# A change to a kernel

A Trainium2 kernel in Tile. Each change is traced through the code before it is run; then its result is given, and at the end why.

## The inputs

From the reference program:

~~~python
D_MODEL = 1024
BATCH = 1
SEQ = 1024
DEPTH = 1
N_HEADS = 8
N_KV_HEADS = 2
HEAD_DIM = 64
ATTN_WIDTH = N_HEADS * HEAD_DIM
CONV_CH = D_MODEL - ATTN_WIDTH
N_IDX_HEADS = 8
IDX_DIM = 64
TOPK_MAX = 256
CONV_K = 31
D_FF = 4 * D_MODEL
ROPE_THETA = 500000.0
Q_BLOCK = 128
EPS = 1e-6
SPLITS = (ATTN_WIDTH, N_KV_HEADS * HEAD_DIM, N_KV_HEADS * HEAD_DIM,
          N_IDX_HEADS * IDX_DIM, IDX_DIM, N_IDX_HEADS, 2 * CONV_CH)
D_IN = ATTN_WIDTH + 4 * N_KV_HEADS * HEAD_DIM // 2 + N_IDX_HEADS * IDX_DIM + IDX_DIM + N_IDX_HEADS + 2 * CONV_CH
kernel_name = "hybrid_dsa_conformer_adaln_layer"
_drawn_inputs = setup_inputs
def setup_inputs(seed: int = 0) -> dict:
    key = jax.random.key(seed)
    ks = jax.random.split(key, 20)
    f32 = jnp.float32
    nrm = lambda k, shp, s: jax.random.normal(k, shp, f32) * s
    x = jax.random.normal(ks[0], (BATCH, SEQ, D_MODEL), f32)
    c = jax.random.normal(ks[1], (BATCH, D_MODEL), f32)
    offset = jax.random.randint(ks[2], (BATCH, 1), 0, 1024, dtype=jnp.int32)
    positions = offset + jnp.arange(SEQ, dtype=jnp.int32)[None, :]
    return {
        "x": x,
        "c": c,
        "positions": positions,
        "w_ada": nrm(ks[3], (DEPTH, D_MODEL, 6 * D_MODEL), 0.5 * D_MODEL ** -0.5),
        "b_ada": nrm(ks[4], (DEPTH, 6 * D_MODEL), 0.01),
        "g_mix": 1.0 + nrm(ks[5], (DEPTH, D_MODEL), 0.02),
        "w_in": nrm(ks[6], (DEPTH, D_MODEL, D_IN), D_MODEL ** -0.5),
        "conv_w": nrm(ks[7], (DEPTH, CONV_K, CONV_CH), CONV_K ** -0.5),
        "conv_b": nrm(ks[8], (DEPTH, CONV_CH), 0.01),
        "conv_norm_g": 1.0 + nrm(ks[9], (DEPTH, CONV_CH), 0.02),
        "conv_norm_b": nrm(ks[10], (DEPTH, CONV_CH), 0.01),
        "w_out": nrm(ks[11], (DEPTH, D_MODEL, D_MODEL), D_MODEL ** -0.5),
        "g_mlp": 1.0 + nrm(ks[12], (DEPTH, D_MODEL), 0.02),
        "w_up": nrm(ks[13], (DEPTH, D_MODEL, D_FF), D_MODEL ** -0.5),
        "w_down": nrm(ks[14], (DEPTH, D_FF, D_MODEL), D_FF ** -0.5),
        "g_final": 1.0 + nrm(ks[15], (D_MODEL,), 0.02),
    }
def setup_inputs(seed=0):
    import zlib
    import numpy as np
    out = dict(_drawn_inputs(seed))
    spreads = {}
    factors = {'b_ada': 3.574,
     'g_mix': 8.0,
     'conv_b': 53.506,
     'conv_norm_g': 108.381,
     'conv_norm_b': 200.0,
     'g_mlp': 17.474,
     'g_final': 21.138}
    for name, (base, spread) in spreads.items():
        noise = np.random.default_rng([zlib.crc32(name.encode()), seed]).standard_normal(out[name].shape)
        drawn = base * np.exp(spread * noise) if base else spread * noise
        out[name] = __import__('jax').numpy.asarray(drawn.astype(out[name].dtype))
    for name, factor in factors.items():
        out[name] = (out[name] * factor).astype(out[name].dtype)
    return out
~~~

## The kernel

This version passes the check below. Parts that the changes do not touch are left out, as marked.

~~~python
from contextlib import ExitStack, contextmanager
from fractions import Fraction
import concourse.bass as bass
import concourse.tile as tile
from concourse import mybir
from concourse._compat import with_exitstack
from concourse.masks import make_identity
FT = mybir.dt.float32
FR = mybir.dt.float32r
BF = mybir.dt.bfloat16
I32 = mybir.dt.int32
U8 = mybir.dt.uint8
AF = mybir.ActivationFunctionType
OP = mybir.AluOpType
S = 1024
D = 1024
KD = D // 128
NB = S // 128
NH = 8
HD = 64
TOPK = 256
F_FF = 4096
CCH = 512
CK = 31
# ... lines 25 to 33 stand in the diff
def _part(value, bits):
    return Fraction(round(value * 2 ** bits), 2 ** bits)
C1 = _part(TWO_PI, 9)
C2 = _part(TWO_PI - C1, 21)
C3 = _part(TWO_PI - C1 - C2, 33)
# ... lines 39 to 41 left out
def layer(ctx, tc, x, c, positions, w_ada, b_ada, g_mix, w_in, conv_w, conv_b,
          conv_norm_g, conv_norm_b, w_out, g_mlp, w_up, w_down, g_final, out, dump=None):
    nc = tc.nc
    V, A, P, T, SP = nc.vector, nc.scalar, nc.gpsimd, nc.tensor, nc.sync
    x, positions = x[0], positions[0]
    w_ada, w_in, conv_w, w_out, w_up, w_down = (a[0] for a in (w_ada, w_in, conv_w, w_out, w_up, w_down))
    out = out[0]
    @contextmanager
    def prio(p):
        old = tc.cur_priority
        tc.cur_priority = p
        yield
        tc.cur_priority = old
    def dbg(name, ap):
        if dump and name in dump:
            SP.dma_start(dump[name], ap)
    const = ctx.enter_context(tc.tile_pool(name="const", bufs=1))
    wpool = ctx.enter_context(tc.tile_pool(name="wpool", bufs=1))
    big = ctx.enter_context(tc.tile_pool(name="big", bufs=1))
# ... lines 61 to 73 stand in the diff
        T.matmul(ps, ah, bh, start=first, stop=False)
        T.matmul(ps, ah, bl, start=False, stop=False)
        T.matmul(ps, al, bh, start=False, stop=last)
    def split_w(raw, n, lo_engine=None):
        hi = wpool.tile([128, 1024], FR, name="whi", bufs=4)
        lo = wpool.tile([128, 1024], FR, name="wlo", bufs=4)
        with prio(PR["feed"]):
            A.activation(hi[:, :n], raw[:, :n], AF.Copy)
            (lo_engine or P).tensor_tensor(lo[:, :n], raw[:, :n], hi[:, :n].bitcast(FT), op=OP.subtract)
        return hi, lo
    def load_w(srcs, nch, cols, lo_engine=None):
        raw = wpool.tile([128, 1024], FT, name="wraw", bufs=2)
        v = raw[:, :nch * cols].rearrange("p (k n) -> p k n", k=nch)
        o = 0
        for s, n in srcs:
            SP.dma_start(v[:, :, o:o + n], s)
            o += n
        hi, lo = split_w(raw, nch * cols, lo_engine)
        return (hi[:, :nch * cols].rearrange("p (k n) -> p k n", k=nch),
                lo[:, :nch * cols].rearrange("p (k n) -> p k n", k=nch))
    identr = const.tile([128, 128], FR, name="identr")
    ident = identr.bitcast(FT)
    ones = const.tile([128, 128], FT, name="ones")
    P.memset(ones, 1.0)
    vT = const.tile([128, 84], FT, name="vT")
    cwT = const.tile([128, 4, CK], FT, name="cwT")
# ... lines 100 to 108 left out
    cond = const.tile([128, 8], FT, name="cond")
    condb, bada, gmix, gmlp = vT[:, 0:8], vT[:, 8:56], vT[:, 56:64], vT[:, 64:72]
    convb, cng, cnb = vT[:, 72:76], vT[:, 76:80], vT[:, 80:84]
    def rsqrt(dst, ms, tmp, n):
        P.tensor_tensor(dst, ms, half_c[:, :n], op=OP.pow)
        V.tensor_tensor(tmp, ms, dst, op=OP.mult)
        V.tensor_tensor(tmp, tmp, dst, op=OP.mult)
        V.tensor_scalar(tmp, tmp, -0.5, 1.5, op0=OP.mult, op1=OP.add)
        V.tensor_tensor(dst, dst, tmp, op=OP.mult)
    q_d = dram.tile([S, 512], FT, name="q_d")
    qi_d = dram.tile([S, 512], FT, name="qi_d")
    x2_d = dram.tile([S, D], FT, name="x2_d")
    hT = {}
    with tc.tile_pool(name="start", bufs=1, reuse_waits="tile") as st:
# ... lines 123 to 159 left out
        V.tensor_scalar(mh, mh, 512.0, None, op0=OP.mult)
# ... lines 161 to 188 left out
        for g0 in (0, 4):
            col = slice(g0, g0 + 4)
            V.tensor_scalar(ms[:, col], ms[:, col], 1.0 / D, EPS, op0=OP.mult, op1=OP.add)
            rsqrt(rs[:, col], ms[:, col], tmp1[:, col], 4)
        for b in range(NB):
            V.tensor_scalar(xs[b], xs[b], rs[:, b:b + 1], None, op0=OP.mult)
            for q in range(2):
                t = tp_tile()
                for j in range(4):
                    k = 4 * q + j
                    T.transpose(t[:, j, :], xs[b][:, k * 128:(k + 1) * 128], ident)
                A.copy(xT[:, 4 * q:4 * q + 4, b * 128:(b + 1) * 128], t)
        accs = [st.tile([128, D], FT, name="acc", bufs=2) for _ in range(2)]
        for k in range(KD):
            for part in range(2):
                wa = st.tile([128, D], FT, name="wa", bufs=4)
                SP.dma_start(wa, w_ada[k * 128:(k + 1) * 128, part * D:(part + 1) * D])
                if k:
                    V.scalar_tensor_tensor(accs[part], wa, cond[:, k:k + 1], accs[part], op0=OP.mult, op1=OP.add)
                else:
                    V.tensor_scalar(accs[part], wa, cond[:, 0:1], None, op0=OP.mult)
        pa = mm_tile(16)
        for j in range(16):
            T.matmul(pa[:, j:j + 1], accs[j // 8][:, (j % 8) * 128:(j % 8 + 1) * 128], ones[:, 0:1],
                     start=True, stop=True)
        V.tensor_tensor(modT[:, 0:16], pa[:, 0:16], bada[:, 0:16], op=OP.add)
        sh1 = modT[:, 0:8]
# ... lines 216 to 222 stand in the diff
            for hf in range(2):
                hi, lo = hT[hf]
                A.activation(hi[:, k, :], xk[:, hf * 512:(hf + 1) * 512], AF.Copy)
                (V if (k + hf) % 2 == 0 else P).tensor_tensor(
                    lo[:, k, :], xk[:, hf * 512:(hf + 1) * 512], hi[:, k, :].bitcast(FT), op=OP.subtract)
        for k in range(KD):
            dbg("hT", xT[:, k, :]) if k == 0 else None
# ... lines 230 to 246 stand in the diff
            for i in range(gn):
                mm3(ps[i], hblk(g0 + i, k, 0), hblk(g0 + i, k, 1), *pieces[k], k == 0, k == KD - 1)
        for i in range(gn):
            tc.cur_priority = PR["evac"]
            kt = kk[(g0 + i) // 4][:, (g0 + i) % 4, :]
            A.copy(kt[:, 0:128], ps[i][:, 0:128])
            V.tensor_copy(vv[:, g0 + i, :], ps[i][:, 128:256])
            A.copy(kt[:, 128:192], ps[i][:, 256:320])
            V.tensor_scalar(wi[:, g0 + i, :], ps[i][:, 320:328], float(NH ** -0.5), None, op0=OP.mult)
    def rope(v3, b0, nb, heads, ta, tb_):
        n16 = v3
        n = max(nb, heads)
        cb, sb = (t[:, b0:b0 + nb, None, :].to_broadcast([128, n, 2, 8]) for t in (cs, sn))
        for dst, tab in ((ta, cb), (tb_, sb)):
            V.tensor_tensor(dst.rearrange("p h (u j) -> p h u j", u=2), n16.rearrange("p h (u j) -> p h u j", u=2),
                            tab, op=OP.mult)
        V.tensor_tensor(n16[:, :, 0:8], ta[:, :, 0:8], tb_[:, :, 8:16], op=OP.subtract)
        V.tensor_tensor(n16[:, :, 8:16], ta[:, :, 8:16], tb_[:, :, 0:8], op=OP.add)
# ... lines 265 to 272 stand in the diff
            src = kt[:, :, None, col:col + 64].to_broadcast([128, 4, 2, 64])
            nh = at.tile([128, 4, 2, 64], FR, name="nh", tag="pt", bufs=4)
            nl = at.tile([128, 4, 2, 64], FR, name="nl", tag="pt", bufs=4)
            V.tensor_copy(nh, src)
            V.tensor_tensor(nl, src, nh.bitcast(FT), op=OP.subtract)
            for n, dst in ((nh, hi), (nl, lo)):
                t = tp_tile(FR)
                for i in range(4):
                    T.transpose(t[:, i, :], n[:, i, :, :], identr)
# ... lines 282 to 289 stand in the diff
        A.activation(qs[:, :nh, 0, :], v, AF.Copy)
        V.tensor_tensor(qs[:, :nh, 1, :], v, qs[:, :nh, 0, :].bitcast(FT), op=OP.subtract)
        qT = []
        for h0 in range(0, nh, 4):
            t = tp_tile(FR)
            for i in range(4):
                T.transpose(t[:, i, :], qs[:, h0 + i, :, :], identr)
            qq = at.tile([128, 4, 128], FR, name="qT", bufs=3)
            (A.copy if h0 == 0 else V.tensor_copy)(qq, t.bitcast(FT))
            qT += [qq[:, i, :] for i in range(4)]
        return qT
    def spans(n):
# ... lines 302 to 310 stand in the diff
            else:
                V.tensor_scalar(acc, wa, cond[:, 0:1], None, op0=OP.mult)
        return acc
    def ada_row(part, dst, acc):
        SP.dma_start(dst, bcast_row(b_ada, part * D, D))
        for s in range(2):
            ps = psum.tile([128, 512], FT, name="po")
            T.matmul(ps, ones, acc[:, s * 512:(s + 1) * 512], start=True, stop=True)
            V.tensor_tensor(dst[:, s * 512:(s + 1) * 512], ps, dst[:, s * 512:(s + 1) * 512], op=OP.add)
    def ada_col(part, dst):
        acc = ada_part(part)
        ps = psum.tile([128, 8], FT, name="po")
        for k in range(KD):
            T.matmul(ps[:, k:k + 1], acc[:, k * 128:(k + 1) * 128], ones[:, 0:1], start=True, stop=True)
        V.tensor_tensor(dst, ps, bada[:, part * 8:part * 8 + 8], op=OP.add)
    sh2, a2 = modT[:, 16:24], modT[:, 24:32]
    gt1 = at.tile([128, D], FT, name="gt1")
    ada_row(2, gt1, ada_part(2))
# ... lines 329 to 337 stand in the diff
            w = []
            for k0 in (0, 4):
                h, l = load_w([(win(c0 + 256 * g, 256, k0, 4), 256)], 4, 256)
                w += [(h[:, i, :], l[:, i, :]) for i in range(4)]
            for b in blocks:
                ps = mm_tile(256)
                for k in range(KD):
                    mm3(ps, hblk(b, k, 0), hblk(b, k, 1), *w[k], k == 0, k == KD - 1)
                with prio(PR["evac"]):
                    qe = at.tile([128, 256], FT, name="qe", bufs=2)
                    A.copy(qe, ps)
                    rope(qe.rearrange("p (h d) -> p h d", d=64)[:, :, 0:16], b, 1, 4, *rtmp(4))
                    SP.dma_start(dst[b * 128:(b + 1) * 128, 256 * g:256 * g + 256], qe)
    def load_heads(src, b):
        qn = at.tile([128, 512], FT, name="qn", bufs=2)
# ... lines 353 to 359 stand in the diff
                ps = mc_tile(n)
                T.matmul(ps, qT[h], kih[:, s0:s0 + n], start=True, stop=False)
                T.matmul(ps, qT[h], kil[:, s0:s0 + n], start=False, stop=True)
                rl = at.tile([128, 512], FT, name="rl", tag="pt", bufs=4)[:, :n]
                A.activation(rl, ps, AF.Relu, scale=0.125)
                sc = score[b][:, s0:s0 + n]
                if h == 0:
                    V.tensor_scalar(sc, rl, wi[:, b, h:h + 1], None, op0=OP.mult)
                else:
                    V.scalar_tensor_tensor(sc, rl, wi[:, b, h:h + 1], sc, op0=OP.mult, op1=OP.add)
        d = score[b][:, b * 128:(b + 1) * 128]
# ... lines 371 to 412 stand in the diff
    def search(bs):
        n = len(bs)
# ... lines 415 to 421 stand in the diff
        V.tensor_scalar(bits[:, cols], flag[:, cols], -(1 << 30), None, op0=OP.bitwise_xor)
        for bit in range(30, -1, -1):
# ... lines 424 to 430 stand in the diff
                V.scalar_tensor_tensor(bits[:, col], bits[:, col], (1 << (bit - 1)) if bit else 0, flag[:, col],
# ... lines 432 to 438 stand in the diff
            V.tensor_scalar(thr, bits[:, col].bitcast(FT), -1.0, None, op0=OP.mult)
            e = at.tile([128, S], BF, name="e", tag="pt", bufs=4)[:, :L]
            count(b, thr, OP.is_gt, cnt, e)
            V.tensor_scalar(cnt[:, col], cnt[:, col], float(TOPK), 5.9604652e-08, op0=OP.is_ge, op1=OP.mult)
            V.tensor_scalar(thr2[:, col], thr, -1.0, None, op0=OP.mult)
            V.tensor_tensor(thr2[:, col], thr2[:, col], thr, op=OP.max)
            V.scalar_tensor_tensor(thr, thr2[:, col], cnt[:, col], thr, op0=OP.mult, op1=OP.add)
            count(b, thr, OP.is_gt, cnt, e)
            V.tensor_scalar(cnt[:, col], cnt[:, col], -1.0, float(TOPK), op0=OP.mult, op1=OP.add)
            r = at.tile([128, S], FT, name="r", tag="qs", bufs=1)[:, :L]
            V.tensor_scalar(e, score[b], thr, None, op0=OP.is_equal)
# ... lines 450 to 468 stand in the diff
                ps = mc_tile(n)
                T.matmul(ps, qT[h], kh[:, s0:s0 + n], start=True, stop=False)
                T.matmul(ps, qT[h], kl[:, s0:s0 + n], start=False, stop=True)
                V.tensor_tensor_reduce(sb[:, s0:s0 + n], ps, bias[b][:, s0:s0 + n], 1.0, NEG, op0=OP.add,
                                       op1=OP.max, accum_out=mx[:, i:i + 1])
            if len(sp) == 2:
                V.tensor_tensor(mx[:, 0:1], mx[:, 0:1], mx[:, 1:2], op=OP.max)
            V.tensor_scalar(mx[:, 2:3], mx[:, 0:1], -0.125, None, op0=OP.mult)
            A.activation(sb, sb, AF.Exp, bias=mx[:, 2:3], scale=0.125, accum_out=rsum[:, h:h + 1])
            for i0 in range(0, b + 1, 4):
                ni = min(4, b + 1 - i0)
                t = tp_tile()
                for i in range(ni):
                    T.transpose(t[:, i, :], sb[:, (i0 + i) * 128:(i0 + i + 1) * 128], ident)
                pt = at.tile([128, 4, 128], FT, name="pt", tag="pt", bufs=4)
                A.copy(pt[:, :ni, :], t[:, :ni, :])
                for i in range(ni):
                    T.matmul(po[:, h * 64:(h + 1) * 64], pt[:, i, :],
                             vv[:, i0 + i, 64 * (h // 4):64 * (h // 4) + 64],
                             start=(i0 + i == 0), stop=(i0 + i == b))
        rinv = at.tile([128, 8], FT, name="rinv", bufs=2)
        V.reciprocal(rinv, rsum)
        o = at.tile([128, 512], FT, name="o", tag="qn", bufs=2)
        V.tensor_tensor(o.rearrange("p (h d) -> p h d", d=64), po.rearrange("p (h d) -> p h d", d=64),
                        rinv[:, :, None].to_broadcast([128, 8, 64]), op=OP.mult)
        dbg(f"o{b}", o)
        t = tp_tile()
        for i in range(4):
            T.transpose(t[:, i, :], o[:, i * 128:(i + 1) * 128], ident)
        put(mix[b // 4], slice(0, 4), b, t)
    def put(pair, ks_, b, t):
        hi, lo = pair
        cols = slice((b % 4) * 128, (b % 4 + 1) * 128)
# ... lines 502 to 508 stand in the diff
        st6 = at.tile([128, 6], FT, name="st6", bufs=2)
        mv = at.tile([128, 4], FT, name="mv", bufs=2)
        V.bn_stats(st6, t.rearrange("p a b -> p (a b)"))
        V.bn_aggr(mv[:, 0:2], st6)
        V.tensor_scalar(mv[:, 1:2], mv[:, 1:2], EPS, None, op0=OP.add)
        rsqrt(mv[:, 2:3], mv[:, 1:2], mv[:, 3:4], 1)
        yn = at.tile([128, 4, 128], FT, name="yn", tag="qn", bufs=2)
        V.tensor_scalar(yn, t, mv[:, 0:1], mv[:, 2:3], op0=OP.subtract, op1=OP.mult)
        t = tp_tile()
        ys = at.tile([128, 4, 128], FT, name="ys", tag="pt", bufs=4)
        for j in range(4):
# ... lines 520 to 556 stand in the diff
            for k0 in (0, 4):
                h, l = load_w([(w_out[k0 * 128:(k0 + 4) * 128, n0 * 256:(n0 + 1) * 256]
                                .rearrange("(k p) n -> p k n", p=128), 256)], 4, 256)
                w += [(h[:, i, :], l[:, i, :]) for i in range(4)]
            cols = slice(n0 * 256, (n0 + 1) * 256)
            for b in range(4):
                ps = mm_tile(256)
                for k in range(KD):
                    mm3(ps, mh_[:, k, b * 128:(b + 1) * 128], ml_[:, k, b * 128:(b + 1) * 128], *w[k],
                        k == 0, k == KD - 1)
                with prio(PR["evac"]):
# ... lines 568 to 577 stand in the diff
            q4 = at.tile([128, 4], FT, name="q4", bufs=2)
            A.activation(jk, x2[b], AF.Square, accum_out=q4[:, 0:1])
# ... lines 580 to 618 stand in the diff
            h, l = load_w([(w_up[k0 * 128:(k0 + 4) * 128, f0:f0 + 256].rearrange("(k p) n -> p k n", p=128), 256)],
                          4, 256)
# ... lines 621 to 668 stand in the diff
    import numpy as _np
    import concourse.bacc as _bacc
    from concourse.bass_utils import run_bass_kernel_spmd as _run
    nc = _bacc.Bacc("TRN2", target_bir_lowering=False, num_devices=1)
# ... lines 673 to 677 left out
    args.append(nc.dram_tensor("out_0_dram", (1, S, D), FT, kind="ExternalOutput").ap())
# ... lines 679 to 682 left out
~~~

## The check

Each version is built for the chip and then run in the instruction-level simulator with its race detector on. The run must end, and the outputs must be finite and agree with the reference within bounds. A version can fail by a data race, a semaphore race, a deadlock, NaN or inf, wrong values, a read of memory that it has not written, or a refusal by the build. The simulator fills memory that was never written with NaN and refuses most reads of bytes that still belong to an earlier tile. Tile gives a tile its slot at its first write; tiles of one tag take their slots in the order in which the code first writes them, while other ready work may be reordered; a deadlock over slots is found when the kernel is built. The race detector takes semaphore waits and drains, with what follows from them, as order. Queue order serves between TensorE's matmuls and transposes, except in the row-tile case below; on another engine it does not order a compute instruction's write after an earlier compute instruction's read, whatever the distance. It also counts as data races, when nothing orders them, two engines on one PSUM bank and 32-partition quadrant, reads included; two matmuls from different row tiles of one tiling mode into one bank and quadrant; and two Pool instructions in which different Q7 cores both read or both write the same 16 partitions, the cores being counted from each operand's start partition. A wait on an engine's compute instruction covers its earlier compute instructions. Most reads of SBUF or PSUM bytes last written under another tensor's name are refused, padding included.

## Change 1, to the kernel above

~~~diff
--- before.py
+++ after.py
@@ -25,9 +25,10 @@
 EPS = 1e-6
 NEG = -3.0e38
 EXCL = -1.0e30
+G0 = 8
 PR = {"feed": 20_000, "evac": 30_000, "k": 100_000, "qi": 120_000, "ada": 130_000, "idx": 200_000,
       "small": 150_000, "sign": 210_000, "select": 220_000, "att": 300_000, "q": 400_000, "glu": 350_000,
-      "norm": 500_000, "out": 600_000, "res": 550_000, "conv": 800_000, "mlp": 1_000_000}
+      "norm": 500_000, "out": 600_000, "res": 550_000, "conv0": 340_000, "conv": 800_000, "mlp": 1_000_000}
 MAGIC = 12582912.0
 TWO_PI = Fraction(6283185307179586476925286766559005768394338798750211641949889184615632812572417997,
                   10 ** 81)
@@ -61,13 +62,13 @@
     dram = ctx.enter_context(tc.tile_pool(name="dram", bufs=1, space=bass.MemoryType.DRAM))
     psum = ctx.enter_context(tc.tile_pool(name="psum", bufs=1, space=bass.MemoryType.PSUM))
     def mm_tile(n=512):
-        return psum.tile([128, n], FT, name="mm", bufs=3)
+        return psum.tile([128, n], FT, name="mm", bufs=2)
     def mc_tile(n=512):
-        return psum.tile([128, n], FT, name="mc", bufs=2)
+        return psum.tile([128, n], FT, name="mc", bufs=3)
     def tp_tile(dt=FT):
         return psum.tile([128, 4, 128], dt, name="tp", bufs=2)
-    def half_tile():
-        return big.tile([128, 8, 512], FR, name="half", bufs=4)
+    def half_tile(slot):
+        return big.tile([128, 8, 512], FR, name="half", tag="half" + slot, bufs=1)
     def bcast_row(src, off, n):
         return bass.AP(tensor=src.tensor, offset=src.offset + off, ap=[[0, 128], [1, n]])
     def mm3(ps, ah, al, bh, bl, first, last):
@@ -216,7 +217,7 @@
         a1 = modT[:, 8:16]
         V.scalar_tensor_tensor(a1, a1, 1.0, gmix, op0=OP.add, op1=OP.mult)
         for hf in range(2):
-            hT[hf] = (half_tile(), half_tile())
+            hT[hf] = (half_tile("AC"[hf]), half_tile("BD"[hf]))
         for k in range(KD):
             xk = xT[:, k, :]
             V.tensor_scalar(xk, xk, a1[:, k:k + 1], sh1[:, k:k + 1], op0=OP.mult, op1=OP.add)
@@ -230,17 +231,19 @@
     def hblk(b, k, s):
         return hT[b // 4][s][:, k, (b % 4) * 128:(b % 4 + 1) * 128]
     att = ctx.enter_context(ExitStack())
-    at = att.enter_context(tc.tile_pool(name="att", bufs=1, reuse_waits="tile"))
+    at = att.enter_context(tc.tile_pool(name="att", bufs=1, side="right", reuse_waits="tile"))
+    early = ctx.enter_context(ExitStack())
+    el = early.enter_context(tc.tile_pool(name="early", bufs=1, side="left", reuse_waits="tile"))
     def win(c0, n, k0, nk):
         return w_in[k0 * 128:(k0 + nk) * 128, c0:c0 + n].rearrange("(k p) n -> p k n", p=128)
-    kk = [at.tile([128, 4, 192], FT, name="kk", tag="gy", bufs=6) for _ in range(2)]
+    kk = [el.tile([128, 4, 192], FT, name="kk", tag="gy", bufs=6) for _ in range(2)]
     vv = at.tile([128, NB, 128], FT, name="vv")
     wi = at.tile([128, NB, 8], FT, name="wi", bufs=1)
     pieces = []
     for k0, nk in ((0, 3), (3, 3), (6, 2)):
         h, l = load_w([(win(512, 256, k0, nk), 256), (win(1280, 72, k0, nk), 72)], nk, 328, V if k0 < 6 else P)
         pieces += [(h[:, i, :], l[:, i, :]) for i in range(nk)]
-    for g0, gn in ((0, 3), (3, 3), (6, 2)):
+    for g0, gn in ((0, 2), (2, 2), (4, 2), (6, 2)):
         tc.cur_priority = PR["k"] + 100 * g0
         ps = [mm_tile(328) for _ in range(gn)]
         for k in range(KD):
@@ -265,8 +268,8 @@
     def rtmp(n):
         return (at.tile([128, 8, 16], FT, name="ra", bufs=1)[:, :n, :],
                 at.tile([128, 8, 16], FT, name="rb", bufs=1)[:, :n, :])
-    def stack_keys(col, tag, bufs):
-        hi, lo = (at.tile([128, S], FR, name="keys", tag=tag, bufs=bufs) for _ in range(2))
+    def stack_keys(pool, col, tag, bufs):
+        hi, lo = (pool.tile([128, S], FR, name="keys", tag=tag, bufs=bufs) for _ in range(2))
         for g0 in (0, 4):
             kt = kk[g0 // 4]
             rope(kt[:, :, col:col + 16], g0, 4, 1, *rtmp(4))
@@ -282,8 +285,8 @@
                 A.copy(dst[:, g0 * 128:(g0 + 4) * 128], t.bitcast(FT).rearrange("p a b -> p (a b)"))
         return hi, lo
     tc.cur_priority = PR["k"] + 2000
-    kih, kil = stack_keys(128, "gy", 6)
-    ks = [stack_keys(64 * g, "ks", 4) for g in range(2)]
+    kih, kil = stack_keys(el, 128, "gy", 6)
+    ks = [stack_keys(at, 64 * g, "ks", 4) for g in range(2)]
     def split_heads(src, nh):
         qs = at.tile([128, 8, 2, 64], FR, name="qs", bufs=1)
         v = src.rearrange("p (h d) -> p h d", d=64)
@@ -302,9 +305,9 @@
         return [(0, n)] if n <= 512 else [(0, n // 2), (n // 2, n // 2)]
     def ada_part(part):
         tc.cur_priority = PR["ada"] + 100 * part
-        acc = at.tile([128, D], FT, name="acc", tag="gy", bufs=6)
+        acc = el.tile([128, D], FT, name="acc", tag="gy", bufs=6)
         for k in range(KD):
-            wa = at.tile([128, D], FT, name="wa", tag="sb", bufs=3)
+            wa = at.tile([128, D], FT, name="wa", tag="sb", bufs=2)
             SP.dma_start(wa, w_ada[k * 128:(k + 1) * 128, part * D:(part + 1) * D])
             if k:
                 V.scalar_tensor_tensor(acc, wa, cond[:, k:k + 1], acc, op0=OP.mult, op1=OP.add)
@@ -329,9 +332,9 @@
     ada_col(3, sh2)
     ada_col(4, a2)
     V.scalar_tensor_tensor(a2, a2, 1.0, gmlp, op0=OP.add, op1=OP.mult)
-    order = [7, 6, 5, 4, 3, 2]
-    score = {b: at.tile([128, S], FT, name="sb", bufs=3)[:, :(b + 1) * 128] if b > 5 else
-             at.tile([128, (b + 1) * 128], FT, name=f"score{b}") for b in order}
+    order = [3, 2, 7, 6, 5, 4]
+    srank = {b: i for i, b in enumerate(order)}
+    score = {b: (at if b > 3 else el).tile([128, (b + 1) * 128], FT, name=f"score{b}") for b in order}
     def proj_heads(c0, blocks, dst, pr):
         tc.cur_priority = pr
         for g in range(2):
@@ -353,7 +356,7 @@
         SP.dma_start(qn, src[b * 128:(b + 1) * 128, :])
         return split_heads(qn, 8)
     def index_scores(b):
-        tc.cur_priority = PR["idx"] + 1000 * (7 - b)
+        tc.cur_priority = PR["idx"] + 1000 * srank[b]
         qT = load_heads(qi_d, b)
         for h in range(NH):
             for s0, n in spans((b + 1) * 128):
@@ -371,42 +374,41 @@
         P.affine_select(d, d, pattern=[[-1, 128]], compare_op=OP.is_ge, fill=NEG, base=0, channel_multiplier=1)
         dbg(f"score{b}", score[b])
     ych, glus = {}, {}
-    def glu_chunk(j):
-        tc.cur_priority = PR["glu"] + 1000 * j
+    def glu_chunk(j, hf):
+        tc.cur_priority = PR["glu"] + 1000 * (j + 4 * hf)
         w = []
         for k0 in (0, 4):
             h, l = load_w([(win(1352 + 128 * j, 128, k0, 4), 128), (win(1864 + 128 * j, 128, k0, 4), 128)], 4, 256)
             w += [(h[:, i, :], l[:, i, :]) for i in range(4)]
-        gl = at.tile([128, CK - 1 + S], FT, name="glu", tag="gy", bufs=6)
-        glus[j] = gl
-        P.memset(gl[:, 0:CK - 1], 0.0)
-        for hf in range(2):
-            ph, pl = hT[hf]
-            pa, pg = mm_tile(), mm_tile()
-            for o, p in ((128, pg), (0, pa)):
-                for k in range(KD):
-                    h, l = w[k]
-                    mm3(p, h[:, o:o + 128], l[:, o:o + 128], ph[:, k, :], pl[:, k, :], k == 0, k == KD - 1)
-            gh = gl[:, CK - 1 + hf * 512:CK - 1 + (hf + 1) * 512]
-            with prio(PR["evac"]):
-                A.activation(gh, pg, AF.Sigmoid)
-                V.tensor_tensor(gh, pa, gh, op=OP.mult)
-    def conv_chunk(j):
-        tc.cur_priority = PR["conv"] + 1000 * j
-        y = at.tile([128, S], FT, name="y", tag="gy", bufs=6)
-        ych[j] = y
-        gl = glus[j]
-        V.tensor_scalar(y, gl[:, 0:S], cwT[:, j, 0:1], convb[:, j:j + 1], op0=OP.mult, op1=OP.add)
+        if hf == 0:
+            glus[j] = el.tile([128, CK - 1 + S], FT, name="glu", tag="gy", bufs=6)
+            P.memset(glus[j][:, 0:CK - 1], 0.0)
+        ph, pl = hT[hf]
+        pa, pg = mm_tile(), mm_tile()
+        for o, p in ((128, pg), (0, pa)):
+            for k in range(KD):
+                h, l = w[k]
+                mm3(p, h[:, o:o + 128], l[:, o:o + 128], ph[:, k, :], pl[:, k, :], k == 0, k == KD - 1)
+        gh = glus[j][:, CK - 1 + hf * 512:CK - 1 + (hf + 1) * 512]
+        with prio(PR["evac"]):
+            A.activation(gh, pg, AF.Sigmoid)
+            V.tensor_tensor(gh, pa, gh, op=OP.mult)
+    def conv_chunk(j, hf):
+        tc.cur_priority = PR["conv" if hf else "conv0"] + 1000 * j
+        if hf == 0:
+            ych[j] = el.tile([128, S], FT, name="y", tag="gy", bufs=6)
+        y = ych[j][:, hf * 512:(hf + 1) * 512]
+        gl = glus[j][:, hf * 512:hf * 512 + 512 + CK - 1]
+        V.tensor_scalar(y, gl[:, 0:512], cwT[:, j, 0:1], convb[:, j:j + 1], op0=OP.mult, op1=OP.add)
         for tap in range(1, CK):
-            V.scalar_tensor_tensor(y, gl[:, tap:tap + S], cwT[:, j, tap:tap + 1], y, op0=OP.mult, op1=OP.add)
-        dbg(f"y{j}", y)
+            V.scalar_tensor_tensor(y, gl[:, tap:tap + 512], cwT[:, j, tap:tap + 1], y, op0=OP.mult, op1=OP.add)
     bias = {0: caus[:, 128:256], 1: caus}
     bits = const.tile([128, 8], I32, name="bits")
     flag = const.tile([128, 8], I32, name="flag")
     cnt = const.tile([128, 8], FT, name="cnt")
     thrs = const.tile([128, 8], FT, name="thrs")
     thr2 = const.tile([128, 8], FT, name="thr2")
-    wide = {b: at.tile([128, (b + 1) * 128], BF, name=f"bias{b}") for b in (7, 6)}
+    sj = at.tile([128, S], U8, name="sj")
     def count(b, thr, op, dst, jk):
         jk = jk[:, :(b + 1) * 128]
         V.tensor_scalar(jk, score[b], thr, 0.0, op0=op, op1=OP.add, accum_out=dst[:, b:b + 1])
@@ -415,7 +417,6 @@
         c0 = bs[-1]
         cols = slice(c0, c0 + n)
         tc.cur_priority = PR["small"]
-        sj = wide[7].bitcast(U8) if bs[0] == 7 else at.tile([128, (bs[0] + 1) * 128], U8, name=f"sj{c0}")
         for b in bs:
             count(b, 0.0, OP.is_ge, cnt, sj)
         V.tensor_scalar(flag[:, cols], cnt[:, cols], float(TOPK), -1.0, op0=OP.is_lt, op1=OP.mult)
@@ -424,7 +425,7 @@
             for b in bs:
                 L = (b + 1) * 128
                 col = slice(b, b + 1)
-                with prio(PR["sign"] + 1000 * (7 - b)):
+                with prio(PR["sign"] + 1000 * srank[b]):
                     A.activation(sj[:, :L], score[b], AF.Sign, bias=bits[:, col].bitcast(FT), accum_out=cnt[:, col])
                 V.tensor_scalar(flag[:, col], cnt[:, col], float(2 * TOPK - 1 - L), float(1 << bit),
                                 op0=OP.is_lt, op1=OP.mult)
@@ -432,7 +433,7 @@
                                        op0=OP.bitwise_xor, op1=OP.bitwise_xor)
     def select(bs):
         for b in bs:
-            tc.cur_priority = PR["select"] + 1000 * (7 - b)
+            tc.cur_priority = PR["select"] + 1000 * srank[b]
             L = (b + 1) * 128
             col = slice(b, b + 1)
             thr = thrs[:, col]
@@ -450,19 +451,20 @@
             V.tensor_tensor_scan(r, e, e, 0.0, op0=OP.add, op1=OP.bypass)
             V.scalar_tensor_tensor(e, r, cnt[:, col], e, op0=OP.is_gt, op1=OP.mult)
             V.scalar_tensor_tensor(e, score[b], thr, e, op0=OP.is_lt, op1=OP.add)
-            bt = wide[b] if b > 5 else score[b].bitcast(BF)[:, :L]
+            bt = score[b].bitcast(BF)[:, :L]
             V.tensor_scalar(bt, e, EXCL, None, op0=OP.mult)
             bias[b] = bt
     mix = {}
+    arank = {0: 0, 1: 1, 2: 2, 3: 3, 7: 4, 6: 5, 5: 6, 4: 7}
     def attention(b):
         L = (b + 1) * 128
-        tc.cur_priority = PR["att"] + 2000 * (7 - b)
+        tc.cur_priority = PR["att"] + 2000 * arank[b]
         qT = load_heads(q_d, b)
         po = psum.tile([128, 512], FT, name="po")
         rsum = at.tile([128, 8], FT, name="rsum", bufs=2)
         for h in range(NH):
             kh, kl = ks[h // 4]
-            sb = at.tile([128, S], FT, name="sb", bufs=3)[:, :L]
+            sb = at.tile([128, S], FT, name="sb", bufs=2)[:, :L]
             mx = at.tile([128, 4], FT, name="mx", bufs=3)
             sp = spans(L)
             for i, (s0, n) in enumerate(sp):
@@ -502,7 +504,7 @@
         A.copy(hi[:, ks_, cols], t)
         V.tensor_tensor(lo[:, ks_, cols], t, hi[:, ks_, cols].bitcast(FT), op=OP.subtract)
     def conv_norm(b):
-        tc.cur_priority = PR["norm"] + 1000 * (7 - b)
+        tc.cur_priority = PR["norm"] + 1000 * b
         t = tp_tile()
         for j in range(4):
             T.transpose(t[:, j, :], ych[j][:, b * 128:(b + 1) * 128], ident)
@@ -520,37 +522,17 @@
             T.transpose(t[:, j, :], yn[:, j, :], ident)
             A.activation(ys[:, j, :], t[:, j, :], AF.Silu, bias=cnb[:, j:j + 1], scale=cng[:, j:j + 1])
         put(mix[b // 4], slice(4, 8), b, ys)
-    proj_heads(768, order, qi_d, PR["qi"])
-    for b in order:
-        index_scores(b)
-    for bs in ([7, 6], [5, 4], [3, 2]):
-        search(bs)
-    glu_chunk(0)
-    glu_chunk(1)
-    proj_heads(0, [7, 6, 5, 4, 3, 2, 1, 0], q_d, PR["q"])
-    glu_chunk(2)
-    conv_chunk(0)
-    glu_chunk(3)
-    conv_chunk(1)
-    select([7, 6])
-    mix[1] = (half_tile(), half_tile())
-    attention(7)
-    attention(6)
-    select([5, 4])
-    attention(5)
-    attention(4)
-    conv_chunk(2)
-    conv_chunk(3)
-    mix[0] = (half_tile(), half_tile())
-    for b in (7, 6, 5, 4, 3, 2, 1, 0):
-        conv_norm(b)
     h2T = {}
     def out_proj(hf):
-        tc.cur_priority = PR["out"] - 10000 * hf
+        tc.cur_priority = PR["out"] + 10000 * hf
         mh_, ml_ = mix[hf]
-        x2 = {}
+        if hf == 0:
+            x2t = big.tile([128, 4, D], FT, name="x2", tag="halfC", bufs=1)
+            x2 = {b: x2t[:, b, :] for b in range(4)}
+        else:
+            x2 = {b: at.tile([128, D], FT, name="x2", tag=t, bufs=n)
+                  for b, (t, n) in enumerate((("score7", 1), ("sb", 2), ("sb", 2), ("qs", 1)))}
         for b in range(4):
-            x2[b] = at.tile([128, D], FT, name="x2", tag="gy", bufs=6)
             SP.dma_start(x2[b], x[(4 * hf + b) * 128:(4 * hf + b + 1) * 128, :])
         for n0 in range(4):
             w = []
@@ -568,10 +550,10 @@
                     tm = at.tile([128, 256], FT, name="tm2", tag="qe", bufs=2)
                     V.tensor_tensor(tm, ps, gt1[:, cols], op=OP.mult)
                     P.tensor_tensor(x2[b][:, cols], x2[b][:, cols], tm, op=OP.add)
-        h2T[hf] = (half_tile(), half_tile())
+        h2T[hf] = (half_tile("DB"[hf]), half_tile("AC"[hf]))
         for b in range(4):
             bb = 4 * hf + b
-            tc.cur_priority = PR["res"] - 20000 * hf + 1000 * b
+            tc.cur_priority = PR["res"] + 20000 * hf + 1000 * b
             SP.dma_start(x2_d[bb * 128:(bb + 1) * 128, :], x2[b])
             dbg(f"x2{bb}", x2[b])
             jk = at.tile([128, S], BF, name="jk", tag="pt", bufs=4)
@@ -580,39 +562,18 @@
             V.tensor_scalar(q4[:, 1:2], q4[:, 0:1], 1.0 / D, EPS, op0=OP.mult, op1=OP.add)
             rsqrt(q4[:, 2:3], q4[:, 1:2], q4[:, 3:4], 1)
             V.tensor_scalar(x2[b], x2[b], q4[:, 2:3], None, op0=OP.mult)
-            for q in range(2):
-                t = tp_tile()
-                hr = at.tile([128, 4, 128], FT, name="hr", tag="pt", bufs=4)
-                for j in range(4):
-                    k = 4 * q + j
-                    T.transpose(t[:, j, :], x2[b][:, k * 128:(k + 1) * 128], ident)
-                    A.activation(hr[:, j, :], t[:, j, :], AF.Identity, bias=sh2[:, k:k + 1],
-                                 scale=a2[:, k:k + 1])
-                put(h2T[hf], slice(4 * q, 4 * q + 4), bb, hr)
-    select([3, 2])
-    out_proj(1)
-    for b in (3, 2, 1, 0):
-        attention(b)
-    out_proj(0)
-    att.close()
-    tc.cur_priority = PR["mlp"]
-    ml_ = ctx.enter_context(tc.tile_pool(name="mlp", bufs=1, reuse_waits="tile"))
-    gfin = ml_.tile([128, D], FT, name="gfin")
-    SP.dma_start(gfin, bcast_row(g_final, 0, D))
-    acc = {b: ml_.tile([128, D], FT, name=f"acc{b}") for b in range(NB)}
-    gt2 = ml_.tile([128, D], FT, name="gt2")
-    def gate2():
-        acc2 = ml_.tile([128, D], FT, name="g2acc")
+        tc.cur_priority = PR["res"] + 20000 * hf + 5000
+        hi, lo = h2T[hf]
         for k in range(KD):
-            wa = ml_.tile([128, D], FT, name="wa", tag="xr", bufs=2)
-            SP.dma_start(wa, w_ada[k * 128:(k + 1) * 128, 5 * D:6 * D])
-            if k:
-                V.scalar_tensor_tensor(acc2, wa, cond[:, k:k + 1], acc2, op0=OP.mult, op1=OP.add)
-            else:
-                V.tensor_scalar(acc2, wa, cond[:, 0:1], None, op0=OP.mult)
-        ada_row(5, gt2, acc2)
-    NG = F_FF // 256
-    for fg in range(NG):
+            t = tp_tile()
+            for b in range(4):
+                T.transpose(t[:, b, :], x2[b][:, k * 128:(k + 1) * 128], ident)
+            hr = at.tile([128, 512], FT, name="hr", tag="pt", bufs=4)
+            A.activation(hr, t.rearrange("p a b -> p (a b)"), AF.Identity, bias=sh2[:, k:k + 1], scale=a2[:, k:k + 1])
+            A.copy(hi[:, k, :], hr)
+            V.tensor_tensor(lo[:, k, :], hr, hi[:, k, :].bitcast(FT), op=OP.subtract)
+    acc = {}
+    def mlp_group(pool, fg, halves, first, bufs, up_ps, down_ps):
         f0 = fg * 256
         w = []
         for k0 in (0, 4):
@@ -621,48 +582,118 @@
             w += [(h[:, i, :], l[:, i, :]) for i in range(4)]
         uh, ul, wd = {}, {}, {}
         for fc in range(2):
-            uh[fc] = ml_.tile([128, S], FR, name="uh", bufs=3)
-            ul[fc] = ml_.tile([128, S], FR, name="ul", bufs=3)
-            for hf in (1, 0):
+            for hf in halves:
+                uh[fc, hf] = pool.tile([128, 512], FR, name="uh", bufs=bufs)
+                ul[fc, hf] = pool.tile([128, 512], FR, name="ul", bufs=bufs)
                 hh, hl = h2T[hf]
-                ps = mc_tile()
+                ps = up_ps()
                 for k in range(KD):
                     wh, wl = w[k]
                     mm3(ps, wh[:, fc * 128:(fc + 1) * 128], wl[:, fc * 128:(fc + 1) * 128], hh[:, k, :], hl[:, k, :],
                         k == 0, k == KD - 1)
-                rl = ml_.tile([128, 512], FT, name="rl", bufs=2)
+                rl = pool.tile([128, 512], FT, name="rl", bufs=2)
                 A.activation(rl, ps, AF.Relu)
                 V.tensor_tensor(rl, rl, rl, op=OP.mult)
-                cols = slice(hf * 512, (hf + 1) * 512)
-                A.copy(uh[fc][:, cols], rl)
-                V.tensor_tensor(ul[fc][:, cols], rl, uh[fc][:, cols].bitcast(FT), op=OP.subtract)
+                A.copy(uh[fc, hf], rl)
+                V.tensor_tensor(ul[fc, hf], rl, uh[fc, hf].bitcast(FT), op=OP.subtract)
         for fc in range(2):
             h, l = load_w([(w_down[f0 + fc * 128:f0 + (fc + 1) * 128, None, :], 1024)], 1, 1024)
             wd[fc] = (h[:, 0, :], l[:, 0, :])
-        if fg == 3:
+        for hf in halves:
+            for b in range(4 * hf, 4 * hf + 4):
+                for s in range(2):
+                    ps = down_ps(s)
+                    cols = slice(s * 512, (s + 1) * 512)
+                    for fc in range(2):
+                        r = slice((b % 4) * 128, (b % 4 + 1) * 128)
+                        mm3(ps, uh[fc, hf][:, r], ul[fc, hf][:, r], wd[fc][0][:, cols], wd[fc][1][:, cols],
+                            fc == 0, fc == 1)
+                    if first:
+                        A.copy(acc[b][:, cols], ps)
+                    else:
+                        V.tensor_tensor(acc[b][:, cols], ps, acc[b][:, cols], op=OP.add)
+                yield b
+    proj_heads(768, order, qi_d, PR["qi"])
+    for b in order:
+        index_scores(b)
+    for bs in ([3, 2], [7, 6], [5, 4]):
+        search(bs)
+    proj_heads(0, [0, 1, 2, 3, 4, 5, 6, 7], q_d, PR["q"])
+    for j in range(4):
+        glu_chunk(j, 0)
+    conv_chunk(0, 0)
+    conv_chunk(1, 0)
+    for j in range(4):
+        glu_chunk(j, 1)
+    for hf, j in ((1, 0), (0, 2), (1, 1), (0, 3), (1, 2), (1, 3)):
+        conv_chunk(j, hf)
+    select([3, 2])
+    mix[0] = (half_tile("A"), half_tile("B"))
+    for b in range(4):
+        attention(b)
+    for b in range(4):
+        conv_norm(b)
+    out_proj(0)
+    select([7, 6])
+    mix[1] = (half_tile("B"), half_tile("C"))
+    attention(7)
+    for b in range(4, 8):
+        conv_norm(b)
+    attention(6)
+    select([5, 4])
+    attention(5)
+    attention(4)
+    early.close()
+    NG = F_FF // 256
+    tc.cur_priority = PR["mlp"]
+    m0 = ctx.enter_context(tc.tile_pool(name="mlp0", bufs=1, side="left", reuse_waits="tile"))
+    for b in range(4):
+        acc[b] = m0.tile([128, D], FT, name=f"acc{b}")
+    for fg in range(G0):
+        for _ in mlp_group(m0, fg, (0,), fg == 0, 2, mm_tile, lambda s: mm_tile()):
+            pass
+    out_proj(1)
+    att.close()
+    tc.cur_priority = PR["mlp"]
+    m1 = ctx.enter_context(tc.tile_pool(name="mlp1", bufs=1, side="right", reuse_waits="tile"))
+    gfin = m1.tile([128, D], FT, name="gfin")
+    SP.dma_start(gfin, bcast_row(g_final, 0, D))
+    gt2 = m1.tile([128, D], FT, name="gt2")
+    for b in range(4, 8):
+        acc[b] = m1.tile([128, D], FT, name=f"acc{b}")
+    def gate2():
+        acc2 = m1.tile([128, D], FT, name="g2acc")
+        for k in range(KD):
+            wa = m1.tile([128, D], FT, name="wa", tag="xr", bufs=2)
+            SP.dma_start(wa, w_ada[k * 128:(k + 1) * 128, 5 * D:6 * D])
+            if k:
+                V.scalar_tensor_tensor(acc2, wa, cond[:, k:k + 1], acc2, op0=OP.mult, op1=OP.add)
+            else:
+                V.tensor_scalar(acc2, wa, cond[:, 0:1], None, op0=OP.mult)
+        ada_row(5, gt2, acc2)
+    def finish(b):
+        xr = m1.tile([128, D], FT, name="xr", bufs=2)
+        SP.dma_start(xr, x2_d[b * 128:(b + 1) * 128, :])
+        V.tensor_tensor(acc[b], acc[b], gt2, op=OP.mult)
+        V.tensor_tensor(acc[b], acc[b], xr, op=OP.add)
+        q4 = m1.tile([128, 4], FT, name="q4", bufs=2)
+        A.activation(xr, acc[b], AF.Square, accum_out=q4[:, 0:1])
+        V.tensor_scalar(q4[:, 1:2], q4[:, 0:1], 1.0 / D, EPS, op0=OP.mult, op1=OP.add)
+        rsqrt(q4[:, 2:3], q4[:, 1:2], q4[:, 3:4], 1)
+        V.scalar_tensor_tensor(acc[b], acc[b], q4[:, 2:3], gfin, op0=OP.mult, op1=OP.mult)
+        SP.dma_start(out[b * 128:(b + 1) * 128, :], acc[b])
+    def down_tile(s):
+        return mm_tile() if s else tp_tile().rearrange("p a b -> p (a b)")
+    plan = [(fg, (0, 1)) for fg in range(G0, NG)] + [(fg, (1,)) for fg in range(G0)]
+    left = {0: NG - G0, 1: NG}
+    for i, (fg, halves) in enumerate(plan):
+        for hf in halves:
+            left[hf] -= 1
+        if i == 2:
             gate2()
-        for b in (4, 5, 6, 7, 0, 1, 2, 3):
-            for s in range(2):
-                ps = mm_tile()
-                cols = slice(s * 512, (s + 1) * 512)
-                for fc in range(2):
-                    r = slice(b * 128, (b + 1) * 128)
-                    mm3(ps, uh[fc][:, r], ul[fc][:, r], wd[fc][0][:, cols], wd[fc][1][:, cols], fc == 0, fc == 1)
-                if fg == 0:
-                    A.copy(acc[b][:, cols], ps)
-                else:
-                    V.tensor_tensor(acc[b][:, cols], ps, acc[b][:, cols], op=OP.add)
-            if fg == NG - 1:
-                xr = ml_.tile([128, D], FT, name="xr", bufs=2)
-                SP.dma_start(xr, x2_d[b * 128:(b + 1) * 128, :])
-                V.tensor_tensor(acc[b], acc[b], gt2, op=OP.mult)
-                V.tensor_tensor(acc[b], acc[b], xr, op=OP.add)
-                q4 = ml_.tile([128, 4], FT, name="q4", bufs=2)
-                A.activation(xr, acc[b], AF.Square, accum_out=q4[:, 0:1])
-                V.tensor_scalar(q4[:, 1:2], q4[:, 0:1], 1.0 / D, EPS, op0=OP.mult, op1=OP.add)
-                rsqrt(q4[:, 2:3], q4[:, 1:2], q4[:, 3:4], 1)
-                V.scalar_tensor_tensor(acc[b], acc[b], q4[:, 2:3], gfin, op0=OP.mult, op1=OP.mult)
-                SP.dma_start(out[b * 128:(b + 1) * 128, :], acc[b])
+        for b in mlp_group(m1, fg, halves, False, 6, mc_tile, down_tile):
+            if left[b // 4] == 0:
+                finish(b)
 _INS = ["x", "c", "positions", "w_ada", "b_ada", "g_mix", "w_in", "conv_w", "conv_b", "conv_norm_g",
         "conv_norm_b", "w_out", "g_mlp", "w_up", "w_down", "g_final"]
 def kernel(**inputs):
~~~

### Trace

1. The diff, hunk by hunk.
 - Constants: `G0 = 8`, and a new priority `conv0`.
 - PSUM: `mm` goes from 3 to 2 slots and `mc` from 2 to 3. `half` splits into tags `halfA` to `halfD`, one slot each.
 - Pools: `at` moves to the right. A new left pool `el` holds `gy` (kk, kih/kil, ada acc, glu, y) and scores 2 and 3. `sb` drops to 2 slots.
 - K projection: four groups of two blocks. `stack_keys` takes a pool.
 - Scores: new order, one `sj`, and every bias that `select` writes lies over its score.
 - glu and conv are cut into halves of 512 columns.
 - `out_proj`: `x2` sits in `halfC` for half 0 and in `score7`, `sb`, `sb`, `qs` for half 1. The transposes run per k.
 - MLP: `mlp_group` becomes a generator. Pool `mlp0` handles half 0 for groups 0 to 7. Pool `mlp1` handles the rest, with `finish` and `down_tile`.

2. PSUM banks. Before: mm 3, mc 2, tp 2, po 1, which is 8. After: 2 + 3 + 2 + 1 = 8. The widest tile is 512 fp32, one 2 KiB bank, the limit that the Trainium skill's PSUM page gives for a matmul output. The K groups are (0,2), (2,2), (4,2), (6,2), each with two `mm_tile(328)`. `glu_chunk` uses `pa, pg`, also two. Closed.

3. Does `gy` with 6 slots deadlock? Order of first writes: kk0, kk1, kih, kil, then ada parts 2, 3, 4, then glu0 to glu3, y0, y1, y2, y3.
 - kk frees after `ks`, and the accumulators free after their matmuls. That gives four slots to glu0 to glu3 while kih and kil live.
 - y0 and y1 take the slots that kih and kil leave after `index_scores`, which needs nothing from conv.
 - y2 is first written in the pair `(0, 2)`, just after `(1, 0)` reads glu0 for the last time. y3 in `(0, 3)` comes after `(1, 1)`, which ends glu1.
 Each new tile has a slot freed by earlier code. Closed.

4. Conv halves.
 - hf=0: the view is columns 0 to 541. The memset covers 0 to 29, and `glu_chunk(j, 0)` writes 30 to 541. Tap 30 reads 30 to 541.
 - hf=1: the view is 512 to 1053, and glu half 1 writes 542 to 1053.
 - y column 512 at tap 0 reads glu column 512, as in the old full-width form.
 - `conv_norm(0..3)` reads only y columns below 512, written by half 0.
 Closed.

5. The `half` tags, in code order.
 - A: hT[0] hi, mix[0] hi, h2T[0] lo.
 - B: hT[0] lo, mix[0] lo, mix[1] hi, h2T[1] hi.
 - C: hT[1] hi, x2t, mix[1] lo, h2T[1] lo.
 - D: hT[1] lo, h2T[0] hi.
 Can mix[1] wait on itself? B needs the matmuls of `out_proj(0)`, and C needs the last transposes of x2t. Both come before `attention(7)` in code. h2T[1] follows the matmuls that read mix[1]. x2t is 4 × 1024 × 4 = 16384 bytes, the size of a half tile. No cycle.

6. `bt = score[b].bitcast(BF)[:, :L]` for b = 7 and 6. The last read of `score[b]` is the `is_lt` line that produces `e`; `bt` is written from `e` afterwards. `score7` is reused by `x2` in `out_proj(1)`, after `attention(7)`. `sb` and `qs` are reused after `attention(4)`; all are 4096 bytes wide. Closed.

7. Space.
 - `el`: 6 × 4224 + 1536 + 2048 = 28928 bytes.
 - `mlp0`: four accumulators 16384, uh and ul 8192, rl 4096, total 28672, inside the place `el` leaves.
 - `mlp1`: gfin and gt2 8192, accumulators 16384, uh and ul 24576, rl 4096, g2acc 4096, xr 8192, about 65600.
 - `at`: about 72960 from its visible tiles.
 `mlp1` is smaller than what `att.close()` gives back. Closed.

8. `out_proj` per k: `t[:, b, :]` is block b's transpose, so `hr` has 512 token columns in order and `hi[:, k, :]` takes all of them. `sh2[:, k:k+1]` and `a2[:, k:k+1]` are per feature partition. All four `x2[b]` have been scaled before the k loop. The values hold.

9. `mlp_group` slots. For `mlp0`, halves is `(0,)`, so two uh and two ul live at once with `bufs` 2. Weights are two loads of `w` and two of `wd`, four of the four `whi` slots. For `mlp1` with `(0, 1)`, four of six. The `mm` order puts mlp0's tiles before those of `out_proj(1)`; mlp0 needs h2T[0] and the closed `el`, neither of which waits on `out_proj(1)`. No cycle.

10. Who writes `acc[b]` first? The lines are:
 `if first: A.copy(acc[b][:, cols], ps)`
 `else: V.tensor_tensor(acc[b][:, cols], ps, acc[b][:, cols], op=OP.add)`
 - b = 0 to 3: the call is `mlp_group(m0, fg, (0,), fg == 0, 2, ...)`. At fg = 0 `first` is true, so the copy writes both column halves. At fg = 1 to 7 the add reads written data. Good.
 - b = 4 to 7: `acc[b] = m1.tile([128, D], FT, name=f"acc{b}")` only reserves the tile. The sole calls with half 1 are `mlp_group(m1, fg, halves, False, 6, mc_tile, down_tile)`. `plan[0]` is `(8, (0, 1))`. After b = 0 to 3, b = 4, s = 0 takes the else branch, and VectorE reads `acc[4][:, 0:512]`.
 Does anything fill `acc[4]` earlier? The lines between its creation and the loop are `gate2`, `finish`, `down_tile`, `plan` and `left`. There is no memset, copy or DMA into it. The old kernel's `if fg == 0` copied all eight blocks; the new one starts half 1 at fg = 8 with a literal `False`. Nothing closes this.

11. What the read meets. `mlp1` lies on the right, over bytes that `at` had, so `acc[4]` holds either another tile's data or memory never written. The check refuses both. This holds on every schedule, because the instruction itself is the tile's first access.

12. Remaining places. `left` starts at {0: 8, 1: 16}. At i = 7 left[0] is 0 and blocks 0 to 3 finish; at i = 15 left[1] is 0 and blocks 4 to 7 finish. `gate2` runs at i = 2, so gt2 is ready. `down_tile` hands out `tp` or `mm`, each one bank. No second fault.

13. Weighing. Slots, banks, halves and space all close. One fault is certain: the add for blocks 4 to 7 reads accumulators that no line has initialised. NaN in the output would be its later form if the read were let through, but the refusal of the read comes first. The forecast is a read of unwritten or stale memory at the first down projection of half 1.

Verdict before the run: it reads memory that it has not written, or goes out of bounds (chance of passing: 3 in 100).

### Result

The version read memory that it had not written, or went out of bounds.

~~~text
RuntimeError: Attempt to read data for sbuf tensor acc4_8499 (id: 1012) accessed memory that's potentially conflicting with
  - keys_731 (line 272, id: 85)
  - keys_778 (line 272, id: 96)
~~~

## Trying a fix

Steps 10 and 11 found it: acc4_8499 is acc[4], read by the first half 1 add while its bytes still belong to keys_731 and keys_778, tiles from line 272. Half 1 needs its own first copy at plan entry 0, while half 0 keeps adding there.

~~~diff
--- before.py
+++ after.py
@@ -609,5 +609,5 @@
                         mm3(ps, uh[fc, hf][:, r], ul[fc, hf][:, r], wd[fc][0][:, cols], wd[fc][1][:, cols],
                             fc == 0, fc == 1)
-                    if first:
+                    if hf in first:
                         A.copy(acc[b][:, cols], ps)
                     else:
@@ -651,5 +651,5 @@
         acc[b] = m0.tile([128, D], FT, name=f"acc{b}")
     for fg in range(G0):
-        for _ in mlp_group(m0, fg, (0,), fg == 0, 2, mm_tile, lambda s: mm_tile()):
+        for _ in mlp_group(m0, fg, (0,), (0,) if fg == 0 else (), 2, mm_tile, lambda s: mm_tile()):
             pass
     out_proj(1)
@@ -692,5 +692,5 @@
         if i == 2:
             gate2()
-        for b in mlp_group(m1, fg, halves, False, 6, mc_tile, down_tile):
+        for b in mlp_group(m1, fg, halves, (1,) if i == 0 else (), 6, mc_tile, down_tile):
             if left[b // 4] == 0:
                 finish(b)
~~~

At fg = 8, blocks 4 to 7 are now copied over both 512-column halves before any add; blocks 0 to 3 keep their sums from groups 0 to 7. Half 1 still receives all 16 groups once. No tile, byte or PSUM slot is added. The remaining risk is a fault that the aborted run hid, in finish or in the simulator's later race findings, which keeps the chance below certainty. Chance of passing: 90 in 100.

The patched version passed the check.

The run confirms that half 1 lacked a first copy; the patched version was not run on a chip. The patch cures the fault: `acc[4]` to `acc[7]` are overwritten at plan entry 0 before any add. It gives up no part of the change. The three hunks ran together, so none is proven alone. The hidden fault that the forecast allowed for did not appear.

## Why change 1 failed

The deciding rule comes from the check: most reads of bytes that still belong to an earlier tile are refused, this add's among them, and creating a tile fills nothing. Before the change, `if fg == 0` sent all eight blocks through `A.copy` on their first group.

On a chip, not run, the code would add the product to leftover bytes, so the output would be wrong there too.

The trace in hindsight. The forecast was right, and step 10 decided it by asking who first writes `acc[b]` for each half.

One statement is not borne out. Step 13 says "NaN in the output would be its later form if the read were let through". The message shows bytes under `acc4` as those of `keys` tiles, which held finite keys, so finite wrong values are the likely form.

The recounted totals 28928, 28672 and about 65600 bytes hold, as do the `left` counts and the tag chains. The result settles step 11's alternative of never-written or stale bytes as stale. The patched version keeps every other part, so steps 2 to 9 and 12 led to no failure in this check.

To carry over. When an accumulation loop is split so that parts start at different iterations, check for each part that its own first trip overwrites the accumulator, or that an earlier instruction has initialised it, rather than trusting one flag tied to the old loop index.
